# A change to a kernel

A Trainium2 kernel in raw Bass. Each change is traced through the code before it is run; then its result is given, and at the end why.

## The inputs

From the reference program:

~~~python
D_MODEL = 1024
BATCH = 1
SEQ = 512
DEPTH = 2
GRID_W = 64
CTX_LEN = 256
CHUNK = 128
A_GROUPS = 4
A_W = D_MODEL // 2
A_GROUP_DIM = A_W // A_GROUPS
B_HEAD_DIM = 64
B_W = D_MODEL // 2
B_HEADS = B_W // B_HEAD_DIM
WIN_H = 8
WIN_W = 16
MIX_IN = 2 * A_W + 3 * B_W
MIX_OUT = A_W + B_W
CONV_K = 31
CONV_W = D_MODEL
FFN = 4 * D_MODEL
N_EVEN = (DEPTH + 1) // 2
N_ODD = DEPTH // 2
EPS = 1e-6
NEG = -1e30
CHUNK_2 = 64
Q_BLOCK = 128
N_A_LAYERS = DEPTH // 2
N_B_LAYERS = DEPTH - N_A_LAYERS
HEAD_DIM = 64
FOX_HEADS = D_MODEL // HEAD_DIM
DIFF_HEADS = D_MODEL // (2 * HEAD_DIM)
DIFF_V_DIM = 2 * HEAD_DIM
D_FF = 2816
CONV_WIDTH = 3
ROPE_THETA = 10000.0
LN_EPS = 1e-5
RMS_EPS = 1e-5
DN_ALPHA = (2 * DEPTH) ** 0.25
DN_BETA = (8 * DEPTH) ** -0.25
_drawn_inputs = setup_inputs
def setup_inputs(seed=0):
    out = dict(first_inputs(seed))
    for name, value in second_inputs(seed + 1).items():
        if name != "x":
            out[name + "_2"] = value
    return out
def setup_inputs(seed=0):
    import zlib
    import numpy as np
    out = dict(_drawn_inputs(seed))
    spreads = {}
    factors = {'ctx': 83.264,
     'ln_v_g': 23.121,
     'b_sp': 10.768,
     'rpb': 64.0,
     'b_pw1': 8.0,
     'b_dw': 7.974,
     'ln_c_g': 5.343,
     'ln_c_b': 8.0,
     'b_pw2': 8.0,
     'b_lambda_2': 3.184,
     'b_subln_g_2': 83.556,
     'ffn_conv_b_2': 6.414,
     'c_ctx': 8.0}
    for name, (base, spread) in spreads.items():
        noise = np.random.default_rng([zlib.crc32(name.encode()), seed]).standard_normal(out[name].shape)
        drawn = base * np.exp(spread * noise) if base else spread * noise
        out[name] = __import__('jax').numpy.asarray(drawn.astype(out[name].dtype))
    for name, factor in factors.items():
        out[name] = (out[name] * factor).astype(out[name].dtype)
    return out
~~~

## The kernel

This version passes the check below. Parts that the changes do not touch are left out, as marked.

~~~python
import concourse.bass as bass
from concourse import mybir
from contextlib import ExitStack
F32 = mybir.dt.float32
F32R = mybir.dt.float32r
ALU = mybir.AluOpType
ACT = mybir.ActivationFunctionType
AX = mybir.AxisListType
ALPHA = (2 * 2) ** 0.25
NRAW = 4
NHL = 2
NEGV = -1e30
EPS = (1e-6, 1e-5)
VEC_LAYOUT = [
    ("c", 16), ("b_mod", 96), ("norm_g", 32), ("b_pw1", 16), ("w_dw", 248), ("b_dw", 8),
    ("ln_c_g", 8), ("ln_c_b", 8), ("b_pw2", 8), ("final_g", 8), ("subln_g", 1),
    ("fcw", 264), ("fcb", 88), ("lag", 16), ("lab", 16), ("lfg", 16), ("lfb", 16),
    ("b_f", 1), ("lam", 4), ("eps", 2),
]
VC = {}
_at = 0
for _n, _w in VEC_LAYOUT:
    VC[_n] = _at
    _at += _w
NVEC = _at
class Prog:
    def __init__(self):
        self.q = {n: [] for n in ("pe", "act", "dve", "pool", "sp")}
        self.cnt = {}
    @staticmethod
    def flat(w):
        if w is None:
            return []
        if isinstance(w, tuple) and len(w) == 2 and isinstance(w[0], str):
            return [w]
        return [y for x in w for y in Prog.flat(x)]
    def op(self, eng, sem, fn, *waits, by=1):
        waits = self.flat(waits)
        self.cnt[sem] = self.cnt.get(sem, 0) + by
        self.q[eng].append((waits, fn, sem, by))
        return (sem, self.cnt[sem])
    def pe(self, sem, steps, *waits):
        fns = [s for s in steps if s is not None]
        pending = self.flat(waits)
        for n, s in enumerate(fns):
            if isinstance(s, (tuple, list)):
                pending += self.flat(s)
                continue
            last = n == len(fns) - 1
            if last:
                return self.op("pe", sem, s, *pending)
            self.q["pe"].append((tuple(pending), s, None, 0))
            pending = []
    def steps(self, steps):
        for s in steps:
            if s is None or isinstance(s, (tuple, list)):
                self.q["pe"].append((self.flat(s), None, None, 0))
            else:
                self.q["pe"].append(((), s, None, 0))
    def done(self):
        return [(s, v) for s, v in self.cnt.items() if not s.startswith("dma")]
    def play(self, eng_name, eng, sems):
        seen = {}
        for waits, fn, sem, by in self.q[eng_name]:
            need = {}
            for s, v in waits:
                need[s] = max(v, need.get(s, 0))
            for s, v in need.items():
# ... lines 69 to 74 left out
            if sem is not None:
                ins.then_inc(sems[sem], by)
def MM(out, lhsT, rhs, start, stop, **kw):
    return lambda e: e.matmul(out, lhsT, rhs, start=start, stop=stop, **kw)
def TR(out, in_, ident):
    return lambda e: e.transpose(out, in_, ident)
def TT(out, a, b, op):
    return lambda e: e.tensor_tensor(out, a, b, op)
def TS(out, a, s1, s2, op0, op1=None):
    if op1 is None:
        return lambda e: e.tensor_scalar(out, a, s1, None, op0)
    return lambda e: e.tensor_scalar(out, a, s1, s2, op0, op1)
def STT(out, a, s, b, op0, op1):
    return lambda e: e.scalar_tensor_tensor(out=out, in0=a, scalar=s, in1=b, op0=op0, op1=op1)
def CP(out, a):
    return lambda e: e.tensor_copy(out, a)
def AC(out, a, f, **kw):
    return lambda e: e.activation(out, a, f, **kw)
def DMA(out, a):
    return lambda e: e.dma_start(out, a)
def program(nc, I, out):
    P = Prog()
    op = P.op
    ctx = ExitStack()
    with ctx:
        base = [(nc.sbuf_base + 31) // 32 * 32]
        def at(name, shape, dt, off):
            return nc.alloc_sbuf_tensor_at(name, shape, dt, offset=off)
        def grab(nbytes):
            o = base[0]
            base[0] += (nbytes + 31) // 32 * 32
            return o
        def sb(name, shape, dt=F32):
            n = 4
            for s in shape[1:]:
                n *= s
            return at(name, shape, dt, grab(n))
        RAW = [sb(f"RAW{i}", [128, 2048]) for i in range(NRAW)]
        WHI = [sb(f"WHI{i}", [128, 2048], F32R) for i in range(NHL)]
        WLO = [sb(f"WLO{i}", [128, 2048], F32R) for i in range(NHL)]
        X = sb("X", [128, 8, 512])
        HHI = sb("HHI", [128, 8, 512], F32R)
        HLO = sb("HLO", [128, 8, 512], F32R)
        gofs = grab(32768)
        qofs = grab(16384)
        GHI = at("GHI", [128, 8, 512], F32R, gofs)
        GLO = at("GLO", [128, 8, 512], F32R, gofs + 16384)
# ... lines 122 to 124 left out
        CX = at("CX", [128, 8, 256], F32, gofs)
        HCHI = at("HCHI", [128, 8, 256], F32R, gofs + 8192)
        HCLO = at("HCLO", [128, 8, 256], F32R, gofs + 16384)
        KC = at("KC", [128, 4, 256], F32, gofs + 24576)
        VCX = at("VCX", [128, 2, 512], F32, gofs + 28672)
        YP = at("YP", [128, 8, 542], F32, gofs)
        ACC = sb("ACC", [128, 2048])
        VEC = sb("VEC", [128, NVEC])
        IDT = sb("IDT", [128, 128])
        ONE = sb("ONE", [128, 128])
        SC = sb("SC", [128, 16])
        MOD = sb("MOD", [128, 96])
        MODC = sb("MODC", [128, 16])
        AB = sb("AB", [128, 64])
        SM = sb("SM", [128, 64])
        CM = sb("CM", [128, 128])
        NRM = sb("NRM", [128, 48])
        sofs = base[0]
        room = nc.sbuf_usable_end - sofs
        NT = 14
        assert room >= 16 * 2048, room
        S1, S2 = [at(f"S{i + 1}", [128, 512], F32, sofs + 2048 * (14 + i)) for i in range(2)]
        T = [at(f"T{i}", [128, 512], F32, sofs + 2048 * i) for i in range(NT)]
        PS = [ctx.enter_context(nc.psum_tensor(f"PS{i}", [128, 512], F32)) for i in range(8)]
        def V(name, i=0, p=128):
            return VEC[0:p, VC[name] + i:VC[name] + i + 1]
        def load(name, dst, src, *w):
            return op("sp", "dma_" + name, DMA(dst, src), *w, by=16)
# ... lines 153 to 155 left out
        def w_chunk(w, row0, nk, cols):
            pieces, at_ = [], 0
            for c0, n in cols:
                pieces.append((at_, n, w[row0:row0 + nk * 128, c0:c0 + n].rearrange("(k p) c -> p k c", p=128)))
                at_ += n
            chunks.append(("w", nk, at_, pieces))
        def m_chunk(l, blk, kt):
            chunks.append(("m", l, (blk, kt), I["w_mod"][l, kt * 128:(kt + 1) * 128, blk * 2048:(blk + 1) * 2048]))
        def mods(l, blk):
            return [(l, blk, kt) for kt in range(8)]
        def mix(ws, ms, end=0):
            n = 0
            for i, w in enumerate(ws):
                w_chunk(*w)
                while n < min(len(ms), (i + 1) * len(ms) // (len(ws) - end)):
                    m_chunk(*ms[n])
                    n += 1
        def cols(w, row0, nk, c0, c1):
            return [(w, row0, nk, [(c, 256)]) for c in range(c0, c1, 256)]
# ... lines 175 to 180 left out
        def ffn_ws(l):
            ws = []
            for qd in range(4):
                ws += cols(I["w_ff1"][l], 0, 8, qd * 1024, (qd + 1) * 1024)
                ws += cols(I["w_ff2"][l], qd * 1024, 8, 0, 1024)
            return ws
# ... lines 187 to 192 left out
        GRP = [(0, 8), (8, 8), (16, 6)]
        def cffn_ws(l):
            ws = []
            for g0, n in GRP:
                ws += [(I["ffn_w_in"][l], 0, 8, [(m * 128, 128), (2816 + m * 128, 128)]) for m in range(g0, g0 + n)]
                ws += cols(I["ffn_w_out"][l], g0 * 128, n, 0, 1024)
            return ws
# ... lines 200 to 205 left out
        def fetch(i, *free):
            if i >= len(chunks):
                return
            s = i % NRAW
            kind = chunks[i][0]
            if kind == "m":
                raw_tok[i] = op("sp", f"dma_raw{s}", DMA(RAW[s][:, :], chunks[i][3]), *free, by=16)
            else:
                _, nk, n, pieces = chunks[i]
                view = RAW[s][:, 0:nk * n].rearrange("p (k c) -> p k c", c=n)
                for a, m, src in pieces:
                    raw_tok[i] = op("sp", f"dma_raw{s}", DMA(view[:, :, a:a + m], src), *free, by=16)
# ... lines 218 to 226 left out
        def split(i, low="dve"):
            _, nk, n, _ = chunks[i]
            j = nsplit[0]
            nsplit[0] += 1
            s = j % NHL
            free = hl_free.get(j - NHL)
            w = nk * n
            hi = op("act", "a_whi", AC(WHI[s][:, 0:w], RAW[i % NRAW][:, 0:w], ACT.Copy), raw_tok[i], free)
            lo = op(low, "d_wlo" if low == "dve" else "g_wlo", TT(WLO[s][:, 0:w], RAW[i % NRAW][:, 0:w], WHI[s][:, 0:w], ALU.subtract), hi, raw_tok[i], free)
            hl[i] = (j, lo)
            fetch(i + NRAW, lo)
# ... lines 238 to 254 left out
        ahead = [0]
# ... lines 256 to 290 left out
        def go_on():
            run_ahead(cur[0] - 1)
        bank = {b: None for b in range(8)}
        gb = [0]
        GB = (0, 1, 2, 5, 6)
        HALF = (slice(0, 256), slice(256, 512))
        def next_bank():
            gb[0] = (gb[0] + 1) % 5
            return GB[gb[0]]
        inject = []
        def group(groups):
            for g in groups[:-1]:
                P.steps(g)
                if inject:
                    inject[0][0] -= 1
                    if inject[0][0] <= 0:
                        inject.pop(0)[1]()
            return P.pe("p_gemm", groups[-1])
        def three(o, ch, c0, M, k, x, half, last):
            hi, lo = ch[2][:, k, c0:c0 + M], ch[3][:, k, c0:c0 + M]
            xh, xl, xt = x
            if half is not None:
                sl = HALF[half]
                xh, xl = xh[:, sl], xl[:, sl]
                if isinstance(xt, list):
                    xt = xt[half]
            return [xt, MM(o, hi, xh, k == 0, False), MM(o, hi, xl, False, False), MM(o, lo, xh, False, last)]
        def feat_unit(ch, c0, M, src, N=512, half=None):
            nk = ch[0]
            b = next_bank()
            o = PS[b][0:M, 0:N if half is None else 256]
            gs = [three(o, ch, c0, M, k, src[k], half, k == nk - 1) for k in range(nk)]
            gs[0] = [ch[4], bank[b]] + gs[0]
            t = group(gs)
            hl_free[ch[5]] = t
            return b, o, t
# ... lines 327 to 394 left out
            def unit(m, half, between=None):
                b, o, t = feat_unit(ch[m // 2 - 2], m % 2 * 128, 128, src, half=half)
                if between is not None:
                    between()
                norm_feed(nm, m, half, upd(m, b, o, t, HALF[half]))
                return t
# ... lines 401 to 407 left out
            def two(k):
                norm_apply(nm, 0, k)
                norm_apply(nm, 0, k + 1)
# ... lines 411 to 433 left out
        def tile(n=512):
            i = tn[0]
            tn[0] = (i + 1) % NT
            return i, T[i][:, 0:n], tfree.get(i)
        def fence():
            d = P.done()
            for i in range(NT):
                tfree[i] = d
            return d
        pend = []
        def stat_flush():
            while pend:
                sem, steps, w, after = pend.pop(0)
                after(P.pe(sem, steps, *w))
# ... lines 448 to 457 left out
            def after(m, i=i):
                tfree[i] = m
                stat[0] = m
# ... lines 461 to 463 left out
        def rsqrt(v, y, a, tok):
            t = op("dve", "d_nrm", TS(y.bitcast(mybir.dt.int32), v.bitcast(mybir.dt.int32), -0.5, 1597463007.0,
                                      ALU.mult, ALU.add), tok)
            for _ in range(3):
                t = op("dve", "d_nrm", TT(a, y, y, ALU.mult), t)
                t = op("dve", "d_nrm", STT(a, a, -0.5, v, ALU.mult, ALU.mult), t)
                t = op("dve", "d_nrm", STT(y, a, 1.5, y, ALU.add, ALU.mult), t)
            return t
        def spread(b, c, n, tok):
            return P.pe("p_stat", [MM(PS[b][:, q * 128:(q + 1) * 128], NRM[:, c + q:c + q + 1].to_broadcast([128, 128]),
                                      IDT[:, :], True, True) for q in range(n)], tok, bank[b], t_idt)
# ... lines 475 to 501 left out
        def norm_spec(mean, ecol, A, B, halves=True, keep=True, prep=None):
            return dict(mean=mean, ecol=ecol, A=A, B=B, halves=halves, keep=keep, prep=prep, free={}, last={}, st={}, y={},
                        s={}, h=[(HHI[:, k, :], HLO[:, k, :], [None, None]) for k in range(8)])
# ... lines 505 to 558 left out
        def norm_spread(nm, half):
            b, c = (4, 7)[half], 24 * half
            js = [(4, 0)] + ([(12, 256)] if nm["mean"] else [])
            nrm_free[c] = P.pe("p_stat", [MM(PS[b][:, o + q * 128:o + (q + 1) * 128], NRM[:, c + j + q:c + j + q + 1].to_broadcast([128, 128]),
                                             IDT[:, :], True, True) for j, o in js for q in range(2)], nm["y"][half], bank[b], t_idt)
            nm["r", half] = nrm_free[c]
# ... lines 565 to 588 left out
            def low(j):
                i2, y, c, e = nm["st"][half, j]
                d = op("dve", "d_ap", TT(HLO[:, j, sl], y, HHI[:, j, sl], ALU.subtract), c, e, nm["free"][half])
                if i2 is not None:
                    tfree[i2] = d
                nm["h"][j][2][half] = d
# ... lines 595 to 604 left out
            def low(k):
                i2, y, b, c = st.pop(k)
                d = op("dve", "d_ap", TT(lo[:, k, :], y, hi[:, k, :], ALU.subtract), b, c, wfree)
                if i2 is not None:
                    tfree[i2] = d
                res.append((hi[:, k, :], lo[:, k, :], d))
# ... lines 611 to 634 left out
            def low(k):
                i2, y, c, d = st.pop(k)
                f = op("dve", "d_ap", TT(HLO[:, k, :], y, HHI[:, k, :], ALU.subtract), c, d, wfree)
                if i2 is not None:
                    tfree[i2] = f
                res.append((HHI[:, k, :], HLO[:, k, :], f))
# ... lines 641 to 663 left out
        def sum_squares(x, S, tok, N):
            a = op("act", "a_sq", AC(S[:, 0:N], x[:, 0, :], ACT.Square), tok)
            for k in range(1, 8):
                i, sq, fr = tile(N)
                t = op("act", "a_sq", AC(sq, x[:, k, :], ACT.Square), tok, fr)
                a = tfree[i] = op("dve", "d_sum", TT(S[:, 0:N], S[:, 0:N], sq, ALU.add), t, a)
            def sums():
                stat[0] = P.pe("p_stat", [MM(PS[3][:, q:q + 1], S[:, q * 128:(q + 1) * 128], ONE[:, 0:1], q == 0, True,
                                             skip_group_check=True) for q in range(N // 128)], a, t_one, bank[3])
            return sums
# ... lines 674 to 676 left out
        MB = (0, 1, 2, 5)
# ... lines 678 to 706 left out
        bank[7] = t_mc
        def scale_cols(dst, g, s):
            return STT(AB[:, dst:dst + 8], s, 1.0, g, ALU.add, ALU.mult)
# ... lines 710 to 717 left out
        def norm_ctx():
            sums()
            hc.extend(rms_apply(CX, HCHI, HCLO, lambda k: AB[:, 8 + k:9 + k], lambda k: MODC[:, k:k + 1], 256,
                                rstd(1024, 0, n=2), None, w=t_ab1))
        KT = Q1[:, 0:4, :]
        VT = Q1[:, 4:8, :]
        UT = G1[:, 0:4, :]
        GT = G1[:, 4:8, :]
        QT = G2[:, 0:4, :]
        def evac(eng, dst, b, o, t, *w, scale=None):
            if eng == "act":
                kw = {} if scale is None else dict(scale=scale)
                r = op("act", "a_ev", AC(dst, o, ACT.Copy, **kw), t, *w)
            elif scale is None:
                r = op("dve", "d_ev", CP(dst, o), t, *w)
            else:
                r = op("dve", "d_ev", TS(dst, o, scale, None, ALU.mult), t, *w)
            bank[b] = r
            return r
# ... lines 737 to 770 left out
        proj_read = last_gemm()
        d = fence()
        LNG, WSP, BSP = T[0], T[1], T[2]
# ... lines 774 to 790 left out
        for tt in range(4):
            for g in range(4):
                n_ = tt * 4 + g
                gs = GT[:, tt, g * 128:(g + 1) * 128]
                t3 = op("dve", "d_sg", TS(gs, gs, st6[:, 128 + 2 * n_:129 + 2 * n_], st6[:, 224 + n_:225 + n_], ALU.subtract, ALU.mult), t2)
        for tt in range(4):
            gn[tt] = op("dve", "d_sg", TT(GT[:, tt, :], GT[:, tt, :], LNG[:, :], ALU.mult), t3, t_lng)
        for g in range(4):
            b = next_bank()
            steps = [MM(PS[b][:, tt * 128:(tt + 1) * 128], ONE[0:1, 0:128], BSP[0:1, g * 128:(g + 1) * 128], tt == 0, False,
                        skip_group_check=True) for tt in range(4)]
            for tt in range(4):
                steps.append(gn[tt])
                steps.append(MM(PS[b][:, tt * 128:(tt + 1) * 128], GT[:, tt, g * 128:(g + 1) * 128], WSP[:, g * 128:(g + 1) * 128],
                                False, True, skip_group_check=True))
            t = P.pe("p_sg", steps, bank[b], t_bsp, t_wsp, t_one)
            ta = op("dve", "d_sg", TT(UT[:, g, :], UT[:, g, :], PS[b][:, :], ALU.mult), t)
            bank[b] = ta
            tb = op("act", "a_sg", AC(HHI[:, g, :], UT[:, g, :], ACT.Copy), ta, proj_read)
            tc = op("dve", "d_sg", TT(HLO[:, g, :], UT[:, g, :], HHI[:, g, :], ALU.subtract), tb, proj_read)
            gn["a", g] = tc
        hin = {g: (HHI[:, g, :], HLO[:, g, :], gn["a", g]) for g in range(4)}
        d = fence()
        soff = sofs
        BH = [ACC[:, 896 * i:896 * i + 896].rearrange("p (r c) -> p r c", c=64) for i in range(2)]
        LA = [at(f"LA{i}", [128, 768], F32, soff + 3072 * i) for i in range(3)]
        PTA = at("PTA", [128, 6, 512], F32, soff + 9216)
        MK = at("MK", [128, 128], F32, soff + 21504)
        SA = at("SA", [128, 24], F32, soff + 22016)
        t_mk = load("mk", MK[:, :], I["nmask"], d)
        rp = I["rpb"]
        bh_tok, bh_free = {}, {}
        def load_bh(hh):
            s = hh % 2
            for half in range(2):
                src = rp[hh, :, 1 - half:15 - half, :]
                t = load(f"bh{s}", BH[s][64 * half:64 * half + 64, :, :], src, d, bh_free.get(s))
            kp = MK[:, 0:64].unsqueeze(1).to_broadcast([128, 14, 64])
            ng_ = MK[:, 64:128].unsqueeze(1).to_broadcast([128, 14, 64])
            t = op("pool", "g_bh", TT(BH[s][:, :, :], BH[s][:, :, :], kp, ALU.mult), t, t_mk, d)
            bh_tok[hh] = op("pool", "g_bh", TT(BH[s][:, :, :], BH[s][:, :, :], ng_, ALU.add), t)
        load_bh(0)
        load_bh(1)
        l_free = {}
        items = [(hh, t) for hh in range(8) for t in range(4)]
        s_tok, m_tok, e_tok, p_tok, x_tok, pt_tok = {}, {}, {}, {}, {}, {}
        def a_scores(n):
            hh, t = items[n]
            p0 = 64 * (hh % 2)
            b0, b1 = (0, 1) if n % 2 == 0 else (2, 3)
            q = QT[p0:p0 + 64, hh // 2, t * 128:(t + 1) * 128]
            s_tok[n] = P.pe("p_at", [MM(PS[b0][:, :], q, KT[p0:p0 + 64, hh // 2, :], True, True),
                                     MM(PS[b1][:, 0:256], q, KC[p0:p0 + 64, hh // 2, :], True, True)],
                            bank[b0], bank[b1], d)
        def a_max(n):
            hh, t = items[n]
            b0, b1 = (0, 1) if n % 2 == 0 else (2, 3)
            L, c = LA[n % 3], 8 * (n % 3)
            bias = BH[hh % 2][:, 6 - 2 * t:14 - 2 * t, :]
            a = op("dve", "d_at", TT(L[:, 0:512].rearrange("p (r c) -> p r c", c=64),
                                     PS[b0][:, :].rearrange("p (r c) -> p r c", c=64), bias, ALU.add), s_tok[n], bh_tok[hh], l_free.get(n % 3))
            bank[b0] = a
            b = op("dve", "d_at", lambda e: e.tensor_reduce(SA[:, c + 1:c + 2], PS[b1][:, 0:256], AX.X, ALU.max, negate=True), s_tok[n], d)
            b_ = op("dve", "d_at", lambda e: e.tensor_reduce(SA[:, c:c + 1], L[:, 0:512], AX.X, ALU.max, negate=True), a)
            m_tok[n] = op("dve", "d_at", TT(SA[:, c + 2:c + 3], SA[:, c:c + 1], SA[:, c + 1:c + 2], ALU.min), b, b_)
            if t == 3:
                bh_free[hh % 2] = a
                if hh + 2 < 8:
                    load_bh(hh + 2)
        def a_exp(n):
            b1 = 1 if n % 2 == 0 else 3
            L, c = LA[n % 3], 8 * (n % 3)
            e1 = op("act", "a_at", AC(L[:, 0:512], L[:, 0:512], ACT.Exp, bias=SA[:, c + 2:c + 3], accum_out=SA[:, c + 3:c + 4]), m_tok[n])
            e2 = op("act", "a_at", AC(L[:, 512:768], PS[b1][:, 0:256], ACT.Exp, bias=SA[:, c + 2:c + 3], accum_out=SA[:, c + 4:c + 5]), m_tok[n])
            bank[b1] = e2
            e_tok[n] = [e1, e2]
        def a_norm(n):
            L, c = LA[n % 3], 8 * (n % 3)
            f = op("dve", "d_at", TT(SA[:, c + 5:c + 6], SA[:, c + 3:c + 4], SA[:, c + 4:c + 5], ALU.add), e_tok[n])
            g_ = op("dve", "d_at", lambda e: e.reciprocal(SA[:, c + 6:c + 7], SA[:, c + 5:c + 6]), f)
            p_tok[n] = op("dve", "d_at", TS(L[:, :], L[:, :], SA[:, c + 6:c + 7], None, ALU.mult), g_)
        pta_free = [None]
        def a_trans(n):
            L = LA[n % 3]
            x = P.pe("p_tr", [TR(PS[4][:, j * 128:(j + 1) * 128], L[:, j * 128:(j + 1) * 128], IDT[:, :]) for j in range(4)],
                     p_tok[n], bank[4], t_idt)
            y = P.pe("p_tr", [TR(PS[5][:, j * 128:(j + 1) * 128], L[:, (4 + j) * 128:(5 + j) * 128], IDT[:, :]) for j in range(2)],
                     bank[5])
            l_free[n % 3] = y
            x_tok[n] = [x, y]
        def a_put(n):
            t = items[n][1]
            x, y = x_tok[n]
            v = op("act", "a_at", AC(PTA[:, 0:4, t * 128:(t + 1) * 128], PS[4][:, :].rearrange("p (j q) -> p j q", j=4), ACT.Copy), x, pta_free[0])
            w = op("act", "a_at", AC(PTA[:, 4:6, t * 128:(t + 1) * 128], PS[5][:, 0:256].rearrange("p (j q) -> p j q", j=2), ACT.Copy), y, pta_free[0])
            bank[4], bank[5] = v, w
            pt_tok[n] = [v, w]
        def split_to_h(k, b, src, t, res, wfree):
            x = op("act", "a_at", AC(HHI[:, k, :], src, ACT.Copy), t, wfree)
            y = op("dve", "d_at", TT(HLO[:, k, :], src, HHI[:, k, :], ALU.subtract), x, t, wfree)
            if b is not None:
                bank[b] = y
            res[k] = (HHI[:, k, :], HLO[:, k, :], y)
            return y
        def a_pv(hh):
            p0 = 64 * (hh % 2)
            o = PS[6][p0:p0 + 64, :]
            steps = []
            for j in range(6):
                v = VT[:, j, hh * 64:hh * 64 + 64] if j < 4 else VCX[:, j - 4, hh * 64:hh * 64 + 64]
                steps.append(MM(o, v, PTA[:, j, :], j == 0, j == 5))
            x = P.pe("p_pv", steps, bank[6] if hh % 2 == 0 else None, [pt_tok[hh * 4 + t] for t in range(4)])
            pta_free[0] = x
            if hh % 2:
                split_to_h(4 + hh // 2, 6, PS[6][:, :], x, hin, proj_read)
        def pipeline(n, scores, mx, ex, norm, trans, put, pv, per=4):
            later = {}
            scores(0)
            for i in range(n + 8):
                if i + 1 < n:
                    scores(i + 1)
                if i >= 2 and i - 2 < n and (i - 2) % per == per - 1:
                    for k, f in enumerate(pv((i - 2) // per) or []):
                        later.setdefault(i + k, []).append(f)
                if i < n:
                    mx(i)
                    ex(i)
                if 0 <= i - 1 < n:
                    norm(i - 1)
                    trans(i - 1)
                    put(i - 1)
                for f in later.get(i, []):
                    f()
        pipeline(32, a_scores, a_max, a_exp, a_norm, a_trans, a_put, a_pv)
        acc_tok[0] = fence()
        def mcol(l, which):
            return lambda m: MOD[:, 48 * l + 8 * which + m:48 * l + 8 * which + m + 1]
        def add_gated(gate, *w):
            def upd(m, b, o, t, sl):
                bank[b] = op("dve", "d_x", STT(X[:, m, sl], o, gate(m), X[:, m, sl], ALU.mult, ALU.add), t, w)
                return bank[b]
            return upd
        def spec_mod(l, which, sh, s):
            def prep():
                c = 48 * l + 8 * s
                return op("dve", "d_ab", scale_cols(16, VEC[:, ng + 16 * l + 8 * which:ng + 16 * l + 8 * which + 8],
                                                    MOD[:, c:c + 8]), [mod_done[l, b] for b in range(3)], ("a_ap", P.cnt["a_ap"]))
            return norm_spec(False, 0, lambda k: AB[:, 16 + k:17 + k], mcol(l, sh), keep=False, prep=prep)
        src = [hin[k] for k in range(8)]
        nm = spec_mod(0, 1, 3, 4)
        tail(units(2, src, False), src, add_gated(mcol(0, 2), mod_done[0, 1], mod_done[0, 2]), nm)
        def ffn(l, nm, after):
            h = nm["h"]
            for qd in range(4):
                g = []
                gfree = last_gemm()
                for m, b, o, t in units(4, h, nm if qd == 0 else False):
                    i, z, fr = tile()
                    a = op("act", "a_ev", AC(z, o, ACT.Copy), t, fr)
                    bank[b] = a
                    i2, y, fr2 = tile()
# ... lines 952 to 969 left out
        CO = Q1
        wd = VC["w_dw"]
        NV = 5
        T7 = 24
        DGA = ACC[:, :].rearrange("p (j c) -> p j c", c=128)
        DGB = at("DGB", [128, 15, 128], F32, gofs + 17344)
        DGC = at("DGC", [128, 15, 128], F32, gofs + 25024)
# ... lines 977 to 981 left out
        def tap(m, j, w=None):
            c = VEC[:, wd + m * 31 + j:wd + m * 31 + j + 1]
            if j == 0:
                cv[m] = op("dve", "d_cv", TS(CO[:, m, :], YP[:, m, 0:512], c, V("b_dw", m), ALU.mult, ALU.add), y_t[m], h_read)
            else:
                cv[m] = op("dve", "d_cv", STT(CO[:, m, :], YP[:, m, j:j + 512], c, CO[:, m, :], ALU.mult, ALU.add), cv[m])
        def some(n):
            for _ in range(n):
                other = [x for x in taps if x[0] != last_tile[0]]
                if taps:
                    x = (other or taps)[0]
                    taps.remove(x)
                    last_tile[0] = x[0]
                    tap(*x)
        def some_diags(n):
            for _ in range(n):
                if dq:
                    m, j, D, a_, j0 = dq.pop(0)
                    dg_tok[m, j0] = op("act", "a_dg", AC(D[:, a_, :], IDT[:, :], ACT.Copy,
                                                         scale=VEC[:, wd + m * 31 + j:wd + m * 31 + j + 1]), pads, acc_tok[0])
# ... lines 1002 to 1004 left out
        def glu(m, b0, o0, t0, b1, o1, t1):
            i, sg, fr = tile()
            a = op("act", "a_ev", AC(sg, o1, ACT.Sigmoid, bias=V("b_pw1", 8 + m)), t1, fr)
            bank[b1] = a
            y = op("dve", "d_ff", STT(YP[:, m, 15:527], o0, V("b_pw1", m), sg, ALU.add, ALU.mult), a, t0, t_p0, t_p1)
            bank[b0] = y
            tfree[i] = y
            y_t[m] = y
            if m < NV or m == 7:
                taps.extend((m, j) for j in range(31 if m < NV else T7))
# ... lines 1015 to 1051 left out
        def feed_cv(m):
            feed(m, CO[:, m, :], cv[m], mean=True, first=fed[0] == 0)
            stat_flush()
            fed[0] += 1
# ... lines 1056 to 1066 left out
        def upd(m, b, o, t, sl):
            i, z, fr = tile(sl.stop - sl.start)
            a = op("act", "a_ev", AC(z, o, ACT.Identity, scale=mcol(1, 2)(m), bias=AB[:, 24 + m:25 + m]), t, fr, t_gb)
            bank[b] = a
            tfree[i] = op("dve", "d_x", TT(X[:, m, sl], X[:, m, sl], z, ALU.add), a)
            return tfree[i]
# ... lines 1073 to 1079 left out
        LF, CT = T[0], T[1]
        CKB = [T[2], T[3]]
        LB = [T[4], T[5], T[6]]
        PTB = at("PTB", [128, 4, 512], F32, sofs + 7 * 2048)
        CQ = at("CQ", [128, 64], F32, sofs + 11 * 2048)
        SB = at("SB", [128, 24], F32, sofs + 11 * 2048 + 256)
        b, o, t = q4[0]
        f0 = op("dve", "d_f", TS(LF[0:16, :], o, V("b_f", 0, 16), None, ALU.add), t, d)
        bank[b] = f0
# ... lines 1089 to 1098 left out
        bank[b] = f9
        def qk_tiles(dst, src, scale, w, nch=4):
            for m, *x in units(nch, src, False):
                evac("act" if m % 2 else "dve", dst[:, m, :], *x, w, scale=scale)
        def v_tiles(dst, src, w):
            for cc in range(4):
                ch = take()
                for tt in range(4):
                    evac("act" if tt % 2 else "dve", dst[:, tt, cc * 256:(cc + 1) * 256], *tok_unit(ch, src, tt), w)
        for m in range(2):
            evac("act", G1[:, m, :], *q4[1 + m], d, scale=0.125)
        qk_tiles(G1[:, 2:8, :], h, 0.125, d, 3)
        qk_tiles(G2, h, None, d)
        QV = at("QV", [128, 4, 1024], F32, qofs)
        v_tiles(QV, h, d)
        proj_read = last_gemm()
        d = [fence(), f9]
        hin2 = {}
        items = [(hh, t) for hh in range(16) for t in range(4)]
        ck_tok, ck_free = {}, {}
        def ckb(hh):
            s = hh % 2
            m = P.pe("p_ck", [MM(PS[7][:, :], IDT[0:16, hh:hh + 1].to_broadcast([16, 128]), CT[0:16, :], True, True)], bank[7], f7, d)
            bank[7] = ck_tok[hh] = op("act", "a_ck", AC(CKB[s][:, :], PS[7][:, :], ACT.Copy), m, ck_free.get(s), d)
        ckb(0)
        l_free = {}
        s_tok, m_tok, e_tok, p_tok, x_tok, pt_tok = {}, {}, {}, {}, {}, {}
        PTBS = [PTB, ACC[:, :].rearrange("p (j q) -> p j q", j=4)]
        pt_free = {}
        def b_scores(n):
            hh, t = items[n]
            if t == 1 and hh + 1 < 16:
                ckb(hh + 1)
            p0 = 64 * (hh % 2)
            b = n % 3
            nk = (t + 1) * 128
            s_tok[n] = P.pe("p_at", [MM(PS[b][:, 0:nk], G1[p0:p0 + 64, hh // 2, t * 128:(t + 1) * 128],
                                        G2[p0:p0 + 64, hh // 2, 0:nk], True, True)], bank[b], d)
        def b_max(n):
            hh, t = items[n]
            b, c, L = n % 3, 8 * (n % 3), LB[n % 3]
            nk = (t + 1) * 128
            a = op("dve", "d_at", STT(L[:, 0:nk], PS[b][:, 0:nk], CQ[:, 16 * t + hh:16 * t + hh + 1], CKB[hh % 2][:, 0:nk],
                                      ALU.add, ALU.subtract), s_tok[n], ck_tok[hh], l_free.get(n % 3), d)
            bank[b] = a
            if t == 3:
                ck_free[hh % 2] = a
            a = op("dve", "d_at", TT(L[:, nk - 128:nk], L[:, nk - 128:nk], CM[:, :], ALU.add), a, t_cm)
            m_tok[n] = op("dve", "d_at", lambda e: e.tensor_reduce(SB[:, c:c + 1], L[:, 0:nk], AX.X, ALU.max, negate=True), a)
        def b_exp(n):
            c, L, nk = 8 * (n % 3), LB[n % 3], (items[n][1] + 1) * 128
            e_tok[n] = op("act", "a_at", AC(L[:, 0:nk], L[:, 0:nk], ACT.Exp, bias=SB[:, c:c + 1], accum_out=SB[:, c + 1:c + 2]), m_tok[n])
        def b_norm(n):
            c, L, nk = 8 * (n % 3), LB[n % 3], (items[n][1] + 1) * 128
            r = op("dve", "d_at", lambda e: e.reciprocal(SB[:, c + 2:c + 3], SB[:, c + 1:c + 2]), e_tok[n])
            p_tok[n] = op("dve", "d_at", TS(L[:, 0:nk], L[:, 0:nk], SB[:, c + 2:c + 3], None, ALU.mult), r)
        def tri_trans(L, n):
            t = items[n][1]
            b = 4 + n % 2
            x_tok[n] = P.pe("p_tr", [TR(PS[b][:, j * 128:(j + 1) * 128], L[:, j * 128:(j + 1) * 128], IDT[:, :]) for j in range(t + 1)],
                            p_tok[n], bank[b], t_idt)
            return x_tok[n]
        def tri_put(PTs, n):
            hh, t = items[n]
            b = 4 + n % 2
            s = PS[b][:, 0:(t + 1) * 128].rearrange("p (j q) -> p j q", q=128)
            pt_tok[n] = bank[b] = op("act", "a_at", AC(PTs[hh % 2][:, 0:t + 1, t * 128:(t + 1) * 128], s, ACT.Copy),
                                     x_tok[n], pt_free.get(hh % 2), d)
        def b_trans(n):
            l_free[n % 3] = tri_trans(LB[n % 3], n)
        def b_put(n):
            tri_put(PTBS, n)
        def b_pv(hh):
            p0 = 64 * (hh % 2)
            PT = PTBS[hh % 2]
            steps = [MM(PS[6][p0:p0 + 64, j * 128:512], QV[:, j, hh * 64:hh * 64 + 64], PT[:, j, j * 128:512], j == 0, j == 3)
                     for j in range(4)]
            x = P.pe("p_pv", steps, bank[6] if hh % 2 == 0 else None, [pt_tok[hh * 4 + t] for t in range(4)])
            pt_free[hh % 2] = x
            if hh % 2:
                split_to_h(hh // 2, 6, PS[6][:, :], x, hin2, proj_read)
        pipeline(64, b_scores, b_max, b_exp, b_norm, b_trans, b_put, b_pv)
        fence()
        def add_alpha(al):
            def upd(m, b, o, t, sl):
                bank[b] = op("dve", "d_x", STT(X[:, m, sl], X[:, m, sl], al, o, ALU.mult, ALU.add), t, ("d_ap", P.cnt["d_ap"]))
                return bank[b]
            return upd
        def spec_ln(gname, bname, l, halves=True):
            return norm_spec(True, 1, lambda k: V(gname, 8 * l + k), lambda k: V(bname, 8 * l + k), halves=halves)
        def cffn(l, nm, after):
            h = nm["h"]
            for gi, (g0, n) in enumerate(GRP):
                g = []
                gfree = last_gemm()
                pairs = units(n, h, nm if gi == 0 else False)
                for mm in range(n):
                    m = g0 + mm
                    res = []
                    for u in range(2):
# ... lines 1199 to 1201 left out
                        bc = VC["fcb"] + l * 44 + f
                        i, y, fr = tile()
                        ev = op("act", "a_ev", AC(y, o, ACT.Copy), t, fr)
                        bank[b] = ev
                        i2, z, fr2 = tile()
# ... lines 1207 to 1234 left out
        RC, RS = T[NT], T[NT + 1]
        t_rc = load("rc", RC[:, :], I["ropec"], d)
        t_rs = load("rs", RS[:, :], I["ropes"], d)
        def rope_tiles(dst, src, scale, w, lead=False):
            for m, b, o, t in units(4, src, lead):
                    i, sw, fr = tile()
                    i2, m1, fr2 = tile()
                    for qd in range(4):
                        s = qd ^ 1
                        x = op("act", "a_ev", AC(sw[32 * qd:32 * qd + 32, :], o[32 * s:32 * s + 32, :], ACT.Copy, scale=scale), t, fr)
                    y = op("dve", "d_ff", STT(m1, o, scale, RC[:, :], ALU.mult, ALU.mult), x, fr2, t_rc)
                    bank[b] = y
                    z = op("dve", "d_ff", TT(sw, sw, RS[:, :], ALU.mult), x, t_rs)
                    v = op("dve", "d_ff", TT(dst[:, m, :], sw, m1, ALU.add), z, y, w)
                    tfree[i] = tfree[i2] = v
# ... lines 1250 to 1252 left out
        proj_read = last_gemm()
# ... lines 1254 to 1257 left out
        bank[7] = p4
# ... lines 1259 to 1261 left out
        LAM = SM[:, 21:22]
        SGC = SM[:, 22:23]
        d = [fence(), p7]
        NT = NT_all
        LC = [T[0], T[1], T[2], T[3], T[4], T[5]]
        PTC = [at("PTC", [128, 4, 512], F32, sofs + 6 * 2048), ACC[:, :].rearrange("p (j q) -> p j q", j=4)]
        OS, OQ = T[10], T[11]
        SD = at("SD", [128, 48], F32, sofs + 12 * 2048)
        items = [(hh, t) for hh in range(8) for t in range(4)]
        hin3 = {}
        l_free = {}
        s_tok, m_tok, e_tok, p_tok, x_tok, pt_tok = {}, {}, {}, {}, {}, {}
        pt_free = {}
        def c_scores(n):
            hh, t = items[n]
            p0 = 64 * (hh % 2)
            nk = (t + 1) * 128
            for j in range(2):
                b = 2 * (n % 2) + j
                tl = 4 * j + hh // 2
                s_tok[n, j] = P.pe("p_at", [MM(PS[b][:, 0:nk], G1[p0:p0 + 64, tl, t * 128:(t + 1) * 128],
                                               G2[p0:p0 + 64, tl, 0:nk], True, True)], bank[b], d)
        def c_max(n):
            hh, t = items[n]
            nk, c = (t + 1) * 128, 16 * (n % 3)
            m_tok[n] = []
            ms = [op("dve", "d_at", lambda e, b=2 * (n % 2) + j: e.memset(PS[b][0:64, nk - 64:nk], NEGV), s_tok[n, j]) for j in range(2)]
            for j in range(2):
                m_tok[n].append(op("dve", "d_at", lambda e, b=2 * (n % 2) + j, j=j: e.tensor_reduce(
                    SD[:, c + j:c + j + 1], PS[b][:, 0:nk], AX.X, ALU.max, negate=True), ms[j], s_tok[n, j], d, l_free.get(n % 3)))
        def c_exp(n):
            nk, c = (items[n][1] + 1) * 128, 16 * (n % 3)
            e_tok[n] = []
            for j in range(2):
                b = 2 * (n % 2) + j
                bank[b] = op("act", "a_at", AC(LC[(n % 3) * 2 + j][:, 0:nk], PS[b][:, 0:nk], ACT.Exp, bias=SD[:, c + j:c + j + 1],
                                               accum_out=SD[:, c + 2 + j:c + 3 + j]), m_tok[n][j], l_free.get(n % 3), d)
                e_tok[n].append(bank[b])
        def c_norm(n):
            nk, c = (items[n][1] + 1) * 128, 16 * (n % 3)
            L0, L1 = LC[(n % 3) * 2], LC[(n % 3) * 2 + 1]
            r = op("dve", "d_at", lambda e: e.reciprocal(SD[:, c + 4:c + 6], SD[:, c + 2:c + 4]), e_tok[n])
            r2 = op("dve", "d_at", TS(SD[:, c + 6:c + 7], SD[:, c + 5:c + 6], LAM, None, ALU.mult), r)
            z = op("dve", "d_at", TS(L1[:, 0:nk], L1[:, 0:nk], SD[:, c + 6:c + 7], None, ALU.mult), r2)
            p_tok[n] = op("dve", "d_at", STT(L0[:, 0:nk], L0[:, 0:nk], SD[:, c + 4:c + 5], L1[:, 0:nk], ALU.mult, ALU.subtract), z)
        def c_trans(n):
            l_free[n % 3] = tri_trans(LC[(n % 3) * 2], n)
        def c_put(n):
            tri_put(PTC, n)
        os_free = [None]
        def c_pv(hh):
            PT = PTC[hh % 2]
            steps = [MM(PS[6][:, j * 128:512], QV[:, j, hh * 128:hh * 128 + 128], PT[:, j, j * 128:512], j == 0, j == 3)
                     for j in range(4)]
            x = P.pe("p_pv", steps, bank[6], [pt_tok[hh * 4 + t] for t in range(4)])
            pt_free[hh % 2] = x
            st_ = {}
            def squares():
                a = op("dve", "d_at", CP(OS[:, :], PS[6][:, :]), x, os_free[0], d)
                b = op("act", "a_at", AC(OQ[:, :], OS[:, :], ACT.Square), a, st_free[0], d)
                bank[6] = a
                st_["a"] = a
                st_["m"] = st_free[0] = P.pe("p_ck", [MM(PS[7][:, q:q + 1], OQ[:, q * 128:(q + 1) * 128], ONE[:, 0:1], True, True)
                                                      for q in range(4)], b, bank[7])
            def scale():
                st_["r"] = rstd(128, 1, src=PS[7], tok=st_["m"], rb=7)
            def apply():
                o = op("dve", "d_at", STT(OS[:, :], OS[:, :], SGC, PS[7][:, :], ALU.mult, ALU.mult), st_["r"], st_["a"])
                bank[7] = o
                os_free[0] = split_to_h(hh, None, OS[:, :], o, hin3, proj_read)
            return [squares, scale, apply]
        st_free = [None]
        pipeline(32, c_scores, c_max, c_exp, c_norm, c_trans, c_put, c_pv)
        fence()
        src = [hin3[k] for k in range(8)]
        nm = spec_ln("lag", "lab", 1)
        tail(units(2, src, False), src, add_alpha(ALPHA), nm)
        nmo = spec_ln("lfg", "lfb", 1, halves=False)
        cffn(1, nm, nmo)
        outs = out.rearrange("(k p) t -> p k t", p=128)
        ends = [load("out0", outs[:, :, HALF[0]], X[:, :, HALF[0]], ("a_ap", P.cnt["a_ap"]))]
        norm_stats(nmo, 1)
# ... lines 1344 to 1350 left out
        sems = {s: ctx.enter_context(nc.semaphore(s)) for s in P.cnt}
        block = ctx.enter_context(nc.Block())
        @block.sync
        def _(e):
            P.play("sp", e, sems)
        @block.scalar
        def _(e):
            P.play("act", e, sems)
        @block.vector
        def _(e):
            P.play("dve", e, sems)
        @block.gpsimd
        def _(e):
            P.play("pool", e, sems)
        @block.tensor
        def _(e):
            P.play("pe", e, sems)
LAM_INIT = 0.8 - 0.6 * 0.7408182206817179
def kernel(**inputs):
# ... lines 1370 to 1372 left out
    A = {k: np.asarray(v) for k, v in inputs.items()}
    def col(v):
        return v.reshape(-1, 128).T
    def narrow(v):
        r = np.zeros((128, v.shape[1]), v.dtype)
        r[:v.shape[0]] = v
        return r
    f32 = np.float32
    parts = {
# ... lines 1382 to 1395 left out
        "eps": np.tile(np.array([[1e-6, 1e-5]], f32), (128, 1)),
# ... lines 1397 to 1425 left out
    I = {k[3:]: nc.dram_tensor(k, v.shape, mybir.dt.from_np(v.dtype), kind="ExternalInput").ap() for k, v in arrays.items()}
    out = nc.dram_tensor("out_0", (1024, 512), F32, kind="ExternalOutput").ap()
# ... lines 1428 to 1431 left out
~~~

## The check

Each version is built for the chip and then run in the instruction-level simulator with its race detector on. The run must end, and the outputs must be finite and agree with the reference within bounds. A version can fail by a data race, a semaphore race, a deadlock, NaN or inf, wrong values, a read of memory that it has not written, or a refusal by the build. The simulator fills memory that was never written with NaN and refuses most reads of bytes that still belong to an earlier tile.

## Change 1, to the kernel above

~~~diff
--- before.py
+++ after.py
@@ -814,7 +814,7 @@
         soff = sofs
         BH = [ACC[:, 896 * i:896 * i + 896].rearrange("p (r c) -> p r c", c=64) for i in range(2)]
         LA = [at(f"LA{i}", [128, 768], F32, soff + 3072 * i) for i in range(3)]
-        PTA = at("PTA", [128, 6, 512], F32, soff + 9216)
+        PTAS = [at(f"PTA{i}", [128, 6, 512], F32, soff + (9216, 22144)[i]) for i in range(2)]
         MK = at("MK", [128, 128], F32, soff + 21504)
         SA = at("SA", [128, 24], F32, soff + 22016)
         t_mk = load("mk", MK[:, :], I["nmask"], d)
@@ -869,7 +869,7 @@
             f = op("dve", "d_at", TT(SA[:, c + 5:c + 6], SA[:, c + 3:c + 4], SA[:, c + 4:c + 5], ALU.add), e_tok[n])
             g_ = op("dve", "d_at", lambda e: e.reciprocal(SA[:, c + 6:c + 7], SA[:, c + 5:c + 6]), f)
             p_tok[n] = op("dve", "d_at", TS(L[:, :], L[:, :], SA[:, c + 6:c + 7], None, ALU.mult), g_)
-        pta_free = [None]
+        pta_free = {}
         def a_trans(n):
             L = LA[n % 3]
             x = P.pe("p_tr", [TR(PS[4][:, j * 128:(j + 1) * 128], L[:, j * 128:(j + 1) * 128], IDT[:, :]) for j in range(4)],
@@ -879,10 +879,11 @@
             l_free[n % 3] = y
             x_tok[n] = [x, y]
         def a_put(n):
-            t = items[n][1]
+            hh, t = items[n]
             x, y = x_tok[n]
-            v = op("act", "a_at", AC(PTA[:, 0:4, t * 128:(t + 1) * 128], PS[4][:, :].rearrange("p (j q) -> p j q", j=4), ACT.Copy), x, pta_free[0])
-            w = op("act", "a_at", AC(PTA[:, 4:6, t * 128:(t + 1) * 128], PS[5][:, 0:256].rearrange("p (j q) -> p j q", j=2), ACT.Copy), y, pta_free[0])
+            PTA, fr = PTAS[hh % 2], pta_free.get(hh % 2)
+            v = op("act", "a_at", AC(PTA[:, 0:4, t * 128:(t + 1) * 128], PS[4][:, :].rearrange("p (j q) -> p j q", j=4), ACT.Copy), x, fr)
+            w = op("act", "a_at", AC(PTA[:, 4:6, t * 128:(t + 1) * 128], PS[5][:, 0:256].rearrange("p (j q) -> p j q", j=2), ACT.Copy), y, fr)
             bank[4], bank[5] = v, w
             pt_tok[n] = [v, w]
         def split_to_h(k, b, src, t, res, wfree):
@@ -894,24 +895,32 @@
             return y
         def a_pv(hh):
             p0 = 64 * (hh % 2)
-            o = PS[6][p0:p0 + 64, :]
+            bo = (6, 7)[hh // 2 % 2]
+            PTA = PTAS[hh % 2]
             steps = []
             for j in range(6):
                 v = VT[:, j, hh * 64:hh * 64 + 64] if j < 4 else VCX[:, j - 4, hh * 64:hh * 64 + 64]
-                steps.append(MM(o, v, PTA[:, j, :], j == 0, j == 5))
-            x = P.pe("p_pv", steps, bank[6] if hh % 2 == 0 else None, [pt_tok[hh * 4 + t] for t in range(4)])
-            pta_free[0] = x
-            if hh % 2:
-                split_to_h(4 + hh // 2, 6, PS[6][:, :], x, hin, proj_read)
-        def pipeline(n, scores, mx, ex, norm, trans, put, pv, per=4):
-            later = {}
-            scores(0)
-            for i in range(n + 8):
-                if i + 1 < n:
-                    scores(i + 1)
+                steps.append(MM(PS[bo][p0:p0 + 64, :], v, PTA[:, j, :], j == 0, j == 5))
+            def done(x):
+                pta_free[hh % 2] = x
+            def out_():
+                split_to_h(4 + hh // 2, bo, PS[bo][:, :], pta_free[1], hin, proj_read)
+            gs = [steps[0:2], steps[2:3], steps[3:5], steps[5:6]]
+            return (spaced(gs, lambda: [bank[bo] if hh % 2 == 0 else None] + [pt_tok[hh * 4 + t] for t in range(4)], done),
+                    [(3, out_)] if hh % 2 else [])
+        def pipeline(n, scores, mx, ex, norm, trans, put, pv, ahead, per=4):
+            pe_later, later = {}, {}
+            for i in range(ahead):
+                scores(i)
+            for i in range(n + 12):
+                if i + ahead < n:
+                    scores(i + ahead)
                 if i >= 2 and i - 2 < n and (i - 2) % per == per - 1:
-                    for k, f in enumerate(pv((i - 2) // per) or []):
-                        later.setdefault(i + k, []).append(f)
+                    for l, fs in zip((pe_later, later), pv((i - 2) // per)):
+                        for k, f in fs:
+                            l.setdefault(i + k, []).append(f)
+                for f in pe_later.get(i, []):
+                    f()
                 if i < n:
                     mx(i)
                     ex(i)
@@ -921,7 +930,17 @@
                     put(i - 1)
                 for f in later.get(i, []):
                     f()
-        pipeline(32, a_scores, a_max, a_exp, a_norm, a_trans, a_put, a_pv)
+        def spaced(steps, waits, done):
+            fs = []
+            for k, g in enumerate(steps):
+                if k == 0:
+                    g = [waits()] + g
+                if k < len(steps) - 1:
+                    fs.append((k, lambda g=g: P.steps(g)))
+                else:
+                    fs.append((k, lambda g=g: done(P.pe("p_pv", g))))
+            return fs
+        pipeline(32, a_scores, a_max, a_exp, a_norm, a_trans, a_put, a_pv, 1)
         acc_tok[0] = fence()
         def mcol(l, which):
             return lambda m: MOD[:, 48 * l + 8 * which + m:48 * l + 8 * which + m + 1]
@@ -1170,14 +1189,17 @@
             tri_put(PTBS, n)
         def b_pv(hh):
             p0 = 64 * (hh % 2)
+            bo = (6, 3)[hh // 2 % 2]
             PT = PTBS[hh % 2]
-            steps = [MM(PS[6][p0:p0 + 64, j * 128:512], QV[:, j, hh * 64:hh * 64 + 64], PT[:, j, j * 128:512], j == 0, j == 3)
+            steps = [[MM(PS[bo][p0:p0 + 64, j * 128:512], QV[:, j, hh * 64:hh * 64 + 64], PT[:, j, j * 128:512], j == 0, j == 3)]
                      for j in range(4)]
-            x = P.pe("p_pv", steps, bank[6] if hh % 2 == 0 else None, [pt_tok[hh * 4 + t] for t in range(4)])
-            pt_free[hh % 2] = x
-            if hh % 2:
-                split_to_h(hh // 2, 6, PS[6][:, :], x, hin2, proj_read)
-        pipeline(64, b_scores, b_max, b_exp, b_norm, b_trans, b_put, b_pv)
+            def done(x):
+                pt_free[hh % 2] = x
+            def out_():
+                split_to_h(hh // 2, bo, PS[bo][:, :], pt_free[1], hin2, proj_read)
+            return (spaced(steps, lambda: [bank[bo] if hh % 2 == 0 else None] + [pt_tok[hh * 4 + t] for t in range(4)], done),
+                    [(3, out_)] if hh % 2 else [])
+        pipeline(64, b_scores, b_max, b_exp, b_norm, b_trans, b_put, b_pv, 2)
         fence()
         def add_alpha(al):
             def upd(m, b, o, t, sl):
@@ -1311,13 +1333,13 @@
         os_free = [None]
         def c_pv(hh):
             PT = PTC[hh % 2]
-            steps = [MM(PS[6][:, j * 128:512], QV[:, j, hh * 128:hh * 128 + 128], PT[:, j, j * 128:512], j == 0, j == 3)
+            steps = [[MM(PS[6][:, j * 128:512], QV[:, j, hh * 128:hh * 128 + 128], PT[:, j, j * 128:512], j == 0, j == 3)]
                      for j in range(4)]
-            x = P.pe("p_pv", steps, bank[6], [pt_tok[hh * 4 + t] for t in range(4)])
-            pt_free[hh % 2] = x
             st_ = {}
+            def done(x):
+                pt_free[hh % 2] = st_["x"] = x
             def squares():
-                a = op("dve", "d_at", CP(OS[:, :], PS[6][:, :]), x, os_free[0], d)
+                a = op("dve", "d_at", CP(OS[:, :], PS[6][:, :]), st_["x"], os_free[0], d)
                 b = op("act", "a_at", AC(OQ[:, :], OS[:, :], ACT.Square), a, st_free[0], d)
                 bank[6] = a
                 st_["a"] = a
@@ -1329,9 +1351,10 @@
                 o = op("dve", "d_at", STT(OS[:, :], OS[:, :], SGC, PS[7][:, :], ALU.mult, ALU.mult), st_["r"], st_["a"])
                 bank[7] = o
                 os_free[0] = split_to_h(hh, None, OS[:, :], o, hin3, proj_read)
-            return [squares, scale, apply]
+            return (spaced(steps, lambda: [bank[6]] + [pt_tok[hh * 4 + t] for t in range(4)], done),
+                    [(3, squares), (4, scale), (5, apply)])
         st_free = [None]
-        pipeline(32, c_scores, c_max, c_exp, c_norm, c_trans, c_put, c_pv)
+        pipeline(32, c_scores, c_max, c_exp, c_norm, c_trans, c_put, c_pv, 1)
         fence()
         src = [hin3[k] for k in range(8)]
         nm = spec_ln("lag", "lab", 1)
~~~

### Trace

1. The hunks in order, without judgement:
 - Setup A: `PTA` becomes `PTAS`, two [128, 6, 512] F32 tensors at `soff + 9216` and `soff + 22144`.
 - `pta_free` turns from a one-element list into a dict keyed by `hh % 2`.
 - `a_put` picks the slot and the free token by head parity.
 - `a_pv` uses bank 6 or 7 by head pair, and emits its six matmuls as four groups over four trips. The output split moves to offset 3.
 - `pipeline` gains `ahead` and `pe_later`, and runs `n + 12` trips.
 - `spaced` is new. The A call passes `ahead` 1.
 - `b_pv` uses bank 6 or 3, one matmul per trip. The B call passes `ahead` 2.
 - `c_pv` is spaced on bank 6, with squares, scale and apply at offsets 3, 4 and 5. The C call passes `ahead` 1.

2. Space for `PTAS[1]`. Its size is 6*512*4 = 12288 bytes, so it ends at `soff` + 34432. The `assert` only guarantees 32768, so the total is needed.
 - RAW 32768, WHI and WLO 32768, X, HHI and HLO 49152, gofs 32768, qofs 16384, ACC 8192: 172032.
 - NVEC adds up to 872 columns, which is 3488 bytes: 175520.
 - IDT and ONE 1024, SC 64, MOD 384, MODC 64, AB 256, SM 256, CM 512, NRM 192: 178272.
 - The Trainium skill's SBUF page gives about 208 KiB usable after the descriptor scratch, which is 212992 bytes. Room is about 34720 minus any further reserve. The new tensor fits if that reserve is at most about 288 bytes. The value is not printed, so this stays a small build risk.

3. What `PTAS[1]` covers. `SA` ends at 22016 + 96 = 22112, below 22144, and `PTAS[0]` ends at 21504, where `MK` starts. The new range covers old T[10] (part) to T[13], S1, S2 and 1664 bytes above. Its first writer is `a_put(4)`, with `fr` None. That copy waits `x`, whose transposes wait `p_tok[4]`, which comes from scores that wait `d = fence()`. Earlier users of those bytes are therefore finished. Later users: the next gemms wait `hin` tokens, and the last of these follows the final `p_pv`, so a feed into S1 driven by gemm results comes after it. `feed` itself is partly left out.

4. `spaced` and `Prog`. `waits()` is called inside `spaced` when k is 0, which is at the `pv` call. The result is a list, `steps` turns it into a wait-only entry, and `flat` handles None, tokens and nested lists. `group` already sends such entries. The last group goes through `P.pe`, which returns the token to `done`. The `g=g` defaults freeze each group.

5. Phase A by trips. Head h has `pv` at i = 4h+5, and its groups go out at 4h+5 to 4h+8.
 - h = 0: i = 5 to 8. `a_put(3)` ran at i = 4, so the four `pt_tok` entries exist.
 - `a_put(4)` at i = 5 writes slot 1. `a_put(8)` at i = 9 writes slot 0 again and reads `pta_free[0]`, set by `done` at i = 8.
 - h = 7: i = 33, last group and `out_` at 36, below 44.
 Bank: heads 0, 1 use bank 6, heads 2, 3 use bank 7, heads 4, 5 use bank 6. Head 4 reads `bank[6]` at i = 21, and head 1's `out_` set it at i = 12. The odd head writes partitions 64-127 under the wait of its even partner. Bank 7 is free of other printed A users. The slot and bank rotation in A holds.

6. Could spaced accumulation be damaged by matmuls in between? The skill's PSUM page confines a `start` clear to the written bank and quadrants. The interleaved scores go to banks 0-3 in A and the transposes to 4 and 5. In B scores use 0, 1, 2, transposes 4, 5, `ckb` 7 and output 6 or 3. No interleaved writer shares the open group's bank.

7. Phase B scores with `ahead` 2. `b_scores(i+2)` uses bank (i+2)%3 = (i-1)%3. `b_max(i-1)` was queued on the previous trip and set `bank[b]`. At i = 3, scores(5) takes bank 2, freed by `b_max(2)`. That closes for the score banks.

8. `b_scores` does one more thing: `if t == 1 and hh + 1 < 16: ckb(hh + 1)`. Question: is `ck_free` up to date when the call moves one trip earlier?
 `ckb(hh)` writes `CKB[s]` with s = hh % 2, waiting `m, ck_free.get(s), d`. `ck_free[hh % 2] = a` is set in `b_max` only when t == 3.
 - Prologue: scores(0), scores(1). Item 1 is head 0, t = 1, so `ckb(1)` fills slot 1. No earlier head used it.
 - i = 3: scores(5) is head 1, t = 1, so `ckb(2)` is emitted for slot 0. `ck_free.get(0)` is still None, because `mx(3)`, which is head 0 with t = 3, comes later in the same trip.
 - `b_max(3)` then reads `CKB[0][:, 0:512]`, head 0's row.
 With `ahead` 1, scores(5) was emitted at i = 4, after `mx(3)`, and the token was there.

9. Is the missing token replaced by another path? The copy on ACT waits the `p_ck` matmul, whose waits are `bank[7]` (the copy of `ckb(1)`), `f7` and `d`. Ahead of it on ACT stand `b_exp(2)` and `b_put(1)`, which need `b_max(2)` and `b_norm(1)` at the latest. PE work queued before it reaches no further than trip 2. None of these waits `b_max(3)`. On the other side, `b_max(3)` waits `s_tok[3]`, `ck_tok[0]`, `l_free`, `d`, and not the new copy. So an ACT write of `CKB[0]` and a DVE read of `CKB[0]` are unordered.

10. Middle and last trips. Head hh = 8: i = 31, `ckb(9)` into slot 1, while `b_max(31)` (head 7, t = 3) is still to be queued. `ck_free[1]` holds head 5's token, n = 23, which is stale. Last: hh = 14, i = 55, `ckb(15)` against `b_max(55)` of head 13. It recurs for every head from 1 to 14. There is no cycle of waits here, since the copy waits too little, not too much. If the copy lands first, head 0's last query tile subtracts head 2's row and values are wrong as well, but the unordered pair is met first.

11. Remaining B items. PV for head h goes out at 4h+5 to 4h+8. Head 15: i = 65 to 68, below 76. `pt_free` is set at 4h+8, and head h+2's first put is at 4h+9. Bank 3 versus bank 6 rotates like A. The final `split_to_h` sets `bank[3]`, which later statistics wait for.

12. Phase C. `bank[6]` for head h is read at i = 4h+5, and the previous `squares` set it at i = 4h+4. `st_["x"]` is set in `pe_later` before `squares` runs in `later` on the same trip. `apply` at 4h+10 precedes the next `squares` at 4h+12. Closed; `rstd` is left out but its call is unchanged.

13. Weighing. The build risk of step 2 would come first but rests on an unprinted reserve of more than about 288 bytes. The `CKB` hazard of steps 8 to 10 follows from printed lines: with `ahead` 2, `ckb(hh + 1)` is emitted before the `b_max` whose token it must wait for. The forecast is a failure by a data race between the ACT copy into `CKB[0]` and the DVE read in `b_max(3)`.

Verdict before the run: it fails with a data race (chance of passing: 4 in 100).

### Result

The version failed with a data race.

~~~text
RaceCondition: Single-core race (core 0)
WRITE(T2_86) without proper synchronization with prior op READ(T2_86) which is DVE instruction #1259, but this WRITE is only synchronized with DVE instructions through #1258.
Prior Instruction I-6540 : DVE TensorScalarPtr wait:S[p_tr]>=65 out=[dt.float32@T4_88_set:[[512, 128], [1, 512]]] in=[dt.float32@PS0_set:[[512, 128], [1, 512]], dt.float32@CQ_108_set+48:[[64, 128], [1, 1]], dt.float32@T2_86_set:[[512, 128], [1, 512]]] op0=AluOpType.add reverse0=False op1=AluOpType.subtract reverse1=False apply_transpose=False is_tensor_scalar_addr=False is_scalar_tensor_tensor=True is_tensor_tensor_scan=False negate_second_output=False  update:S[d_at]++1
Current Instruction I-2235 : ACT Activation wait:S[p_ck]>=3 out=[dt.float32@T2_86_set:[[512, 128], [1, 512]]] in=[dt.float32@PS7_set:[[512, 128], [1, 512]], 0, 1, 0] func=ActivationFunctionType.Copy  update:S[a_ck]++1
~~~

## Trying a fix

Steps 8 and 9 found it: `T2_86` is `CKB[0]`. The READ is `b_max(3)`, with `PS0_set` and `CQ_108_set+48` giving t = 3 of head 0. The WRITE, `p_ck` >= 3, is the copy of `ckb(2)`, emitted before `ck_free[0]` was set.

~~~diff
--- before.py
+++ after.py
@@ -1147,5 +1147,5 @@
         def b_scores(n):
             hh, t = items[n]
-            if t == 1 and hh + 1 < 16:
+            if t == 2 and hh + 1 < 16:
                 ckb(hh + 1)
             p0 = 64 * (hh % 2)
~~~

With `ahead` 2, `b_scores(4*hh+2)` is emitted on trip 4*hh, after `b_max(4*hh-1)` set `ck_free` for the slot that `ckb(hh + 1)` fills. Its first reader, `b_max(4*hh+4)`, comes four trips later, so the token exists and no wait cycle forms. `ckb(1)` still meets an unused slot. The build got past the space question. What remains is a hidden fault in phase C or around left-out `feed` lines, which looks small. Chance of passing: 90 in 100.

The patched version passed the check.

The run confirms that the printed race is gone and that no second fault showed in the simulator (not run on a chip). The patch cures the fault: each copy is again emitted after the `b_max` it must wait for. `ahead` 2 stays. `ckb(hh + 1)` gives up its one-trip-earlier issue and is back on trip 4*hh. `b_max` could instead call `ckb(hh + 2)`, where that head exists, after storing `ck_free`, with `ckb(1)` issued beside `ckb(0)` (not run).

## Why change 1 failed

The deciding rule is in the code: a wait holds only tokens that exist at emission. Before the change, `ahead` 1 put `scores(5)` at trip 4, after `mx(3)` had stored the token. The Trainium skill's architecture page calls unsynced concurrent access to the same memory a real hazard, so a chip could get head 2's row in head 0's last tile (not run).

The trace in hindsight. The forecast was right. Step 8 decided it by comparing the places in emission order of `ckb(2)` and `b_max(3)`, which fall in the same trip. Step 9 closed the indirect paths, and its "need `b_max(2)` and `b_norm(1)` at the latest" fits the #1258 bound.

The build doubt of step 2 is settled: this version reached the simulator, and the patched version, which keeps both `PTAS` tensors, passed. The pass also supports the bank and slot rotations of steps 5, 7, 11 and 12. Step 11's "later statistics wait for" likely rests on left-out `norm_stats` lines, and step 3 notes that `feed` is only partly shown.

To carry over. When a software pipeline issues a stage further ahead, check each helper that stage calls under a condition: the free token it reads from a dict must be stored earlier in emission order, in an earlier trip or earlier in the same one, or the wait is silently missing or stale. Between two engines that is a race unless another chain of waits and drains orders the two accesses, so look for one, as step 9 does.
